# A change to a kernel

A Trainium2 kernel in raw Bass. Each change is traced through the code before it is run; then its result is given, and at the end why.

## The inputs

From the reference program:

~~~python
D_MODEL = 1024
BATCH = 1
SEQ = 256
DEPTH = 2
MIX_WIDTH = D_MODEL
HEAD_DIM = 64
ATTN_WIDTH = D_MODEL // 2
N_Q_HEADS = ATTN_WIDTH // HEAD_DIM
N_KV_HEADS = N_Q_HEADS // 4
KV_WIDTH = N_KV_HEADS * HEAD_DIM
WINDOW = 128
BLOCK = 128
ROPE_THETA = 500000.0
ROPE_DIM = HEAD_DIM // 4
CONV_WIDTH = D_MODEL // 4
CONV_K = 3
POOL_WIDTH = D_MODEL // 4
POOL_WINDOWS = (2, 4, 8, 16)
POOL_GROUP = POOL_WIDTH // len(POOL_WINDOWS)
IN_WIDTH = ATTN_WIDTH + 2 * KV_WIDTH + 3 * CONV_WIDTH + POOL_WIDTH
IN_SPLITS = (ATTN_WIDTH,
             ATTN_WIDTH + KV_WIDTH,
             ATTN_WIDTH + 2 * KV_WIDTH,
             ATTN_WIDTH + 2 * KV_WIDTH + CONV_WIDTH,
             ATTN_WIDTH + 2 * KV_WIDTH + 2 * CONV_WIDTH,
             ATTN_WIDTH + 2 * KV_WIDTH + 3 * CONV_WIDTH)
PEER_HEADS = 8
PEER_NKEYS = 128
PEER_EXPERTS = PEER_NKEYS * PEER_NKEYS
PEER_QDIM = 256
PEER_TOPK = 16
PEER_CHUNK = 128
EPS = 1e-6
MASK_VALUE = -1e30
DEPTH_2 = 1
MIX_WIDTH_2 = D_MODEL
def setup_inputs(seed=0):
    out = dict(first_inputs(seed))
    for name, value in second_inputs(seed + 1).items():
        if name != "x":
            out[name + "_2"] = value
    return out
def setup_inputs(seed=0):
    import zlib
    import numpy as np
    out = dict(_drawn_inputs(seed))
    spreads = {}
    factors = {'norm1_g': 3.465,
     'norm2_g': 3.67,
     'q_norm_g': 8.0,
     'k_norm_g': 8.0,
     'attn_sink': 8.0,
     'mix_norm_w_2': 2.824,
     's5_lambda_re_2': 64.0,
     's5_lambda_im_2': 37.752,
     's5_log_dt_2': 38.032,
     's5_b_re_2': 52.384,
     's5_b_im_2': 52.056,
     's5_c_re_2': 54.224,
     's5_c_im_2': 52.008,
     'ssd_conv_b_2': 6.32,
     'ssd_d_2': 168.807,
     'ssd_norm_w_2': 4.289,
     'xa_norm_w_2': 8.0,
     'mem_norm_w_2': 8.0,
     'ffn_norm_w_2': 4.759,
     'ffn_conv_b_2': 33.946,
     'final_norm_w_2': 21.977}
    for name, (base, spread) in spreads.items():
        noise = np.random.default_rng([zlib.crc32(name.encode()), seed]).standard_normal(out[name].shape)
        drawn = base * np.exp(spread * noise) if base else spread * noise
        out[name] = __import__('jax').numpy.asarray(drawn.astype(out[name].dtype))
    for name, factor in factors.items():
        out[name] = (out[name] * factor).astype(out[name].dtype)
    return out
~~~

## The kernel

This version passes the check below. Parts that the changes do not touch are left out, as marked.

~~~python
import math
from contextlib import ExitStack
import concourse.bass as bass
from concourse import mybir
ALU = mybir.AluOpType
ACT = mybir.ActivationFunctionType
F32 = mybir.dt.float32
F32R = mybir.dt.float32r
I32 = mybir.dt.int32
U32 = mybir.dt.uint32
AX_X = mybir.AxisListType.X
P = 128
T = 256
TT = T // P
D = 1024
KD = D // P
DEPTH = 2
EPS = 1e-6
NEG = -1e30
SLOTS = 8
HIGHS = 4
U_PARAMS, N_PARAMS = 0, 2
U_ADA, N_ADA = 2, 16
U_IN, N_IN = 18, 14
U_ADB, N_ADB = 32, 32
U_OUT, N_OUT = 64, 8
U_WQ, N_WQ = 72, 16
U_EXP, N_EXP = 88, 256
PER_LAYER = U_EXP + N_EXP
# ... lines 30 to 39 left out
L_N1, L_N2, L_BADA, L_QG, L_KG, L_CONV, L_PSC, L_SINK = 0, 8, 16, 64, 65, 66, 72, 74
L_COLS = 90
# ... lines 42 to 47 left out
W_CW, W_CB, W_SN, W_SD, W_UD = _cols(56), _cols(14), _cols(6), _cols(6), _cols(2)
W_FW, W_FB = _cols(66), _cols(22)
W_LR, W_LI, W_DT = _cols(8), _cols(8), _cols(8)
W_DTB, W_ALOG = _cols(12), _cols(12)
W_COLS = _at
_at = 0
C_ID, C_ONE, C_BLK, C_ROT, C_TRI, C_CAUS = (_cols(128) for _ in range(6))
# ... lines 55 to 60 stand in the diff
    if i < 2 * AHEAD:
        return i if i < 2 else 2 * i - 2 - i % 2
    if i < 4 * AHEAD - 2:
        return 4 * ((i - 2 * AHEAD) // 2) + 4 + i % 2
    return i
def layer_stream(layer):
    first = layer * PER_LAYER
    parts = [("params", U_PARAMS, N_PARAMS), ("ada", U_ADA, N_ADA), ("in", U_IN, N_IN),
             ("adb", U_ADB, N_ADB - HOISTED), ("out", U_OUT, N_OUT), ("wq", U_WQ, N_WQ)]
# ... lines 70 to 77 stand in the diff
def hoisted_units(layer):
    own = [(layer * PER_LAYER + U_ADB + i, 16 + i) for i in range(N_ADB - HOISTED, N_ADB)]
    after = (layer + 1) * PER_LAYER
    rest = [(after + U_ADA + i, i) for i in range(N_ADA)] + [(after + U_ADB + i, 16 + i) for i in range(N_ADB - HOISTED)]
    return own + rest if layer + 1 < DEPTH else own
PLACES = [layer_stream(layer) for layer in range(DEPTH)]
STREAM = [u for units, _ in PLACES for u in units] + list(range(BASE2, UNITS))
STARTS = [sum(len(units) for units, _ in PLACES[:n]) for n in range(DEPTH + 1)]
# ... lines 86 to 88 left out
    def mark(self, ins, name):
        self.n[name] = self.n.get(name, 0) + 1
        ins.then_inc(self.sems(name), 1)
# ... lines 92 to 94 left out
    def wait(self, name, value):
        self.eng.wait_ge(self.sems(name), value)
def program(nc, wstream, consts, mixconst, crow, xT, memT, pos, vec2, s5b, s5c, wglu, wdt, out):
    ctx = ExitStack()
    with ctx:
        def sb(name, shape, dt=F32):
            return ctx.enter_context(nc.sbuf_tensor(name, shape, dt))
        def two(name, shape):
            at = -(-nc.sbuf_base // 32) * 32
# ... lines 104 to 107 left out
        def rounded(at, *shape):
            return nc.alloc_sbuf_tensor_at(f"part_at_{at}", [P, *shape], F32R, offset=arena_at + 4 * at)[:, :, :]
        RING, RING_LO = two("ring", [P, SLOTS, D])
        H, H_LO = two("normed", [P, KD, T])
        WK, WK_LO = two("work", [P, 2, D])
        HOT = nc.alloc_sbuf_tensor_at("one_hots", [P, HIGHS, D], F32, offset=-(-nc.sbuf_base // 32) * 32)
        RING_HI = sb("ring_hi", [P, HIGHS, D], F32R)
        H32 = WK[:, :, :].rearrange("p a (k t) -> p (a k) t", t=T)
        STAGE = HOT[:, HIGHS - 1, :].rearrange("p (s c) -> p s c", s=2)
        H_HI = sb("normed_hi", [P, KD, T], F32R)
        X = sb("residual", [P, KD, T])
        CST = sb("consts_sb", [P, C_COLS])
        LV = sb("layer_vectors", [P, L_COLS])
        PK = sb("pool_and_keys", [P, 512])
        MOD = sb("modulation", [P, 48])
# ... lines 123 to 128 stand in the diff
        CROW_KEPT = nc.dram_tensor("c_row_kept", (P, D), F32, kind="Internal").ap()
        RAW = [PK[:, 0:512], RS[:, 0:2, :].rearrange("p a t -> p (a t)"), J[:, 0:2, :].rearrange("p a t -> p (a t)")]
        loaded = [ctx.enter_context(nc.semaphore(f"loaded{i}")) for i in range(SLOTS)]
        units_used = ctx.enter_context(nc.semaphore("units_used"))
        pool_of = [ctx.enter_context(nc.semaphore(f"stage{i}")) for i in range(120)]
        named = {}
        def S(name):
            if name not in named:
                named[name] = pool_of[len(named)]
            return named[name]
# ... lines 139 to 144 left out
        def col(t, c):
            return t[:, c:c + 1]
        ident = CST[:, C_ID:C_ID + P]
        ones = CST[:, C_ONE:C_ONE + P]
        blk64 = CST[:, C_BLK:C_BLK + P]
        rot = CST[:, C_ROT:C_ROT + P]
# ... lines 151 to 155 left out
        class Arena:
# ... lines 157 to 172 left out
            def split(self, *shape):
# ... lines 174 to 177 left out
        def stream(sp, base, u0, u1):
            for n in range(base + u0, base + u1):
                sp.wait_ge(units_used, n - (SLOTS - 1))
                sp.dma_start(RING[:, n % SLOTS, :], wstream[STREAM[n]]).then_inc(loaded[n % SLOTS], 16)
        def arrived(eng, base, u):
            eng.wait_ge(loaded[u % SLOTS], base * (16 // SLOTS) + 16 * (u // SLOTS + 1))
        def used(base, u):
            return base + (u + 1)
        class Tiles:
            def __init__(self):
                self.n = 0
            def bank(self, pe):
                return self.bank_after(pe, "bank_emptied")
            def bank_after(self, pe, emptied):
                if self.n >= 4:
                    pe.wait_ge(S(emptied), self.n - 3)
                self.n += 1
                return 2 + (self.n - 1) % 4
            def linear(self, pe, base, u0, n, hi, lo, s0):
                for i in range(n):
                    b = self.bank(pe)
                    pe.wait_ge(S("split"), s0 + i + 1)
                    unit_product(pe, PS[:, b, 0:T], u0 + i, hi, lo).then_inc(units_used, 1)
        def parts_of(u):
            return RING_HI[:, u % HIGHS, :], RING_LO[:, u % SLOTS, :]
        def unit_product(pe, dst, u, hi, lo):
            w_hi, w_lo = parts_of(u)
            for k in range(KD):
                o = slice(k * P, (k + 1) * P)
                pe.matmul(dst, w_hi[:, o], hi[:, k, :], start=(k == 0), stop=False)
                pe.matmul(dst, w_hi[:, o], lo[:, k, :], start=False, stop=False)
                mm = pe.matmul(dst, w_lo[:, o], hi[:, k, :], start=False, stop=(k == KD - 1))
            return mm
# ... lines 211 to 219 left out
        def split_high(act, base, u, fresh):
            arrived(act.eng, base, u)
            if not fresh:
                act.eng.wait_ge(units_used, base + (u - HIGHS + 1))
# ... lines 224 to 228 left out
        def operand_high(act, hi, full, n, ready, name):
            for k in range(n):
                act.wait(ready, k + 1)
# ... lines 232 to 236 left out
        class Drain:
            def __init__(self, eng):
                self.eng, self.n = eng, 0
            def __call__(self):
                self.n += 1
                return 2 + (self.n - 1) % 4
        def norm_squares(act, src, sq, name):
            act(nc.scalar.activation(sq, src, ACT.Square), name + "_squares")
        def norm_sum(pe, sq, n, name, bank=1):
# ... lines 246 to 249 left out
        def norm_inverse(v, width, name, bank=1):
# ... lines 251 to 284 left out
        with nc.Block() as block:
            @block.sync
            def _(sp):
                sp.dma_start(CST[:, :], consts).then_inc(S("inputs"), 16)
                sp.dma_start(X[:, :, :], xT).then_inc(S("inputs"), 16)
                sp.dma_start(posi, pos).then_inc(S("inputs"), 16)
                for u in range(SLOTS):
                    sp.dma_start(RING[:, u, :], wstream[STREAM[u]]).then_inc(loaded[u], 16)
# ... lines 293 to 298 stand in the diff
                reduce_angle(v, red, ang, tmp)
                quarter_turn(v, red2, red, tmp)
            @block.scalar
            def _(sc):
                act = Steps(sc, S)
                act.wait("angle", 10)
                act(sc.activation(COSSIN[:, 0, :], red2, ACT.Sin), "tables")
                act(sc.activation(COSSIN[:, 1, :], red, ACT.Sin), "tables")
        end_of_block()
        at = {}
        for layer in range(DEPTH):
            base = STARTS[layer]
            place = PLACES[layer][1]
            S_ADA, S_IN, S_ADB, S_OUT, S_WQ, S_EXP = (place[n] for n in ("ada", "in", "adb", "out", "wq", "exp"))
            S_END = S_EXP + N_EXP
            a = Arena()
            CROW = a(D)
            MASK = a(512)
# ... lines 317 to 323 stand in the diff
            VP = a(2, 2, P)
            CU = a(2, T + 2)
            CY = a(2, T)
# ... lines 327 to 343 stand in the diff
                def _(pool):
                    pool.memset(VP, 0.0).then_inc(S("cleared"), 1)
                    pool.memset(CU, 0.0).then_inc(S("cleared"), 1)
                    pool.memset(PU, 0.0).then_inc(S("cleared"), 1)
                @block.tensor
                def _(pe):
# ... lines 350 to 408 stand in the diff
                    arrived(sc, base, 0)
                    sc.activation(LV[:, :], RING[:, 0, 0:L_COLS], ACT.Copy).then_inc(units_used, 1)
                    arrived(sc, base, 1)
                    sc.activation(PK[:, :], RING[:, 1, 0:512], ACT.Copy).then_inc(units_used, 1)
                    norm_squares(act, X[:, :, :], SQ, "n1")
                    norm_root(act, "n1")
                    if layer == 0:
                        act.wait("c_row", 16)
                        act(sc.activation(CROW, CROW, ACT.Silu), "c_act")
# ... lines 418 to 447 stand in the diff
                def _(dve):
                    v = Steps(dve, S)
                    dve.wait_ge(units_used, base + N_PARAMS)
# ... lines 451 to 469 stand in the diff
                    for i in range(HIGHS):
# ... lines 471 to 517 stand in the diff
                        v(dve.tensor_scalar(CY[:, i, :], CU[:, i, 0:T], w[0], None, ALU.mult), "conv")
# ... lines 519 to 525 stand in the diff
                        hi = T + 16 - lo
                        v(dve.tensor_tensor(dst[:, :, lo:hi], src[:, :, lo - m:hi - m], src[:, :, lo + n:hi + n],
                                            ALU.add), "pool")
                    for g, src in enumerate((P2, P4, P8, P16)):
# ... lines 530 to 575 stand in the diff
            Q = a(16, T)
            KS = a(32, P)
            V16 = a(32, 16)
            I16 = a(32, 16, dt=U32)
# ... lines 580 to 594 left out
            with nc.Block() as block:
                @block.sync
                def _(sp):
                    stream(sp, base, S_WQ + SLOTS, S_EXP)
                    def spill(p):
                        sp.wait_ge(S("ahead_gelu"), p + 1)
                        sp.dma_start(SPILL[layer, p], STAGE[:, p % 2, :]).then_inc(S(f"spilled{p % 2}"), 16)
# ... lines 602 to 606 left out
                    for q in range(2):
                        sp.wait_ge(S(f"spilled{q}"), 16 * (AHEAD // 2))
                @block.tensor
                def _(pe):
# ... lines 611 to 613 left out
                    def keys(h):
# ... lines 615 to 617 left out
                        for m in range(4):
                            tt, half = m // 2, m % 2
# ... lines 620 to 622 left out
                    for h in range(8):
                        for i in (2 * h, 2 * h + 1):
                            b = tiles.bank_after(pe, "q_copied")
                            pe.wait_ge(S("split"), i + 1)
                            unit_product(pe, PS[:, b, 0:T], S_WQ + i, H_HI, H_LO).then_inc(units_used, 1)
# ... lines 628 to 631 left out
                    def ahead():
                        for p in range(AHEAD):
                            if p >= 2:
                                pe.wait_ge(S("ahead_gelu"), p - 1)
                            for e in range(2):
                                u = S_EXP + 2 * p + e
                                arrived(pe, base, u)
                                for k in range(KD):
# ... lines 640 to 642 left out
                                    if k == KD - 1:
                                        mm.then_inc(units_used, 1)
                                    yield
                    first = ahead()
# ... lines 647 to 667 left out
                def _(sc):
# ... lines 669 to 674 left out
                    nxt = Drain(sc)
# ... lines 676 to 679 left out
                    for i in range(N_WQ):
                        sc.wait_ge(units_used, used(base, S_WQ + i))
# ... lines 682 to 688 left out
                    def ahead_gelu(p):
                        sc.wait_ge(units_used, used(base, S_EXP + 2 * p + 1))
# ... lines 691 to 792 left out
            with nc.Block() as block:
# ... lines 794 to 799 left out
                def _(sp):
                    def reload(p):
                        if p >= 3:
                            sp.wait_ge(S("weighted"), p - 2)
# ... lines 804 to 894 left out
                def _(dve):
                    def low(i, r):
                        dve.wait_ge(S("high"), r * SLOTS + (i + 1 - V0))
                        dve.tensor_tensor(RING_LO[:, i % SLOTS, :], RING[:, i % SLOTS, :],
                                          RING_HI[:, i % HIGHS, :].bitcast(F32), ALU.subtract).then_inc(S("split"), 1)
# ... lines 900 to 966 left out
        base = STARTS[DEPTH]
# ... lines 968 to 977 left out
        there, a.at = a.at, here
        SYQ = a(6, T)
        mix_at = a.at
        MIX = a(8, T)
        a.at = max(a.at, there)
# ... lines 983 to 988 left out
        there, a.at = a.at, here
        SQ = a(KD, T)
        a.at = there
# ... lines 992 to 1005 left out
        MIX_LO = rounded(mix_at, 8, T)
        with nc.Block() as block:
# ... lines 1008 to 1079 left out
                pe.wait_ge(S("bank_emptied"), tiles.n)
# ... lines 1081 to 1105 left out
            def _(sc):
# ... lines 1107 to 1121 left out
                nxt = Drain(sc)
# ... lines 1123 to 1144 left out
                for i in range(14):
                    act.wait("convolved", i + 1)
                    act.mark(sc.activation(XC[:, i, :], XC[:, i, :], ACT.Silu,
                                           bias=V2[:, W_CB + i:W_CB + i + 1]), "xbc")
# ... lines 1149 to 1165 left out
            def _(dve):
# ... lines 1167 to 1242 left out
                nxt = Drain(dve)
# ... lines 1244 to 1275 left out
                v(dve.tensor_copy(LAST, PS[:, b, 24:48].rearrange("p (a b) -> p a b", a=2)), "bank_emptied")
# ... lines 1277 to 1301 left out
                    v(dve.tensor_copy(CB[:, g, :], PS[:, nxt(), 0:384]), "bank_emptied")
# ... lines 1303 to 1341 left out
                v.mark(dve.tensor_copy(MIX_HI2[:, 2:8, :], MIX[:, 2:8, :]), "mix_low")
# ... lines 1343 to 1357 left out
                    v.mark(dve.tensor_tensor(X[:, i, :], PS[:, nxt(), 0:T], X[:, i, :], ALU.add), "bank_emptied")
# ... lines 1359 to 1361 left out
        a.at = keep
        MEM = a(8, T)
        MN, MN_LO, MN_HI = a.split(8, T)
        SQ, SQ2 = a(8, T), a(8, T)
# ... lines 1366 to 1369 left out
        MX, NMX, SUM = a(8), a(8), a(8)
        PTX = a(4, 2, T)
        with nc.Block() as block:
# ... lines 1373 to 1425 left out
            def _(sc):
# ... lines 1427 to 1436 left out
                nxt = Drain(sc)
# ... lines 1438 to 1448 left out
                for h in range(4):
                    act.wait("maxed", h + 1)
                    for qt in range(TT):
                        i = 2 * h + qt
                        act.mark(sc.activation(EX[:, i, :], PS[:, h % 2, qt * T:(qt + 1) * T], ACT.Exp,
                                               bias=NMX[:, i:i + 1], scale=1.0 / 16, accum_out=SUM[:, i:i + 1]), "exps")
# ... lines 1455 to 1460 left out
            def _(dve):
# ... lines 1462 to 1483 left out
                nxt = Drain(dve)
# ... lines 1485 to 1488 left out
                    v(dve.tensor_copy(PTX[:, h, :, :].rearrange("p a b -> p (a b)"), PS[:, nxt(), :]), "bank_emptied")
                for c in range(8):
                    v.wait("attended", c + 1)
                    v(dve.tensor_copy(OX[:, c, :], PS[:, nxt(), 0:T]), "bank_emptied")
# ... lines 1493 to 1497 left out
                    v.mark(dve.tensor_tensor(X[:, i, :], PS[:, nxt(), 0:T], X[:, i, :], ALU.add), "bank_emptied")
# ... lines 1499 to 1501 left out
        a.at = keep
        SQ = a(KD, T)
# ... lines 1504 to 1506 left out
        with nc.Block() as block:
# ... lines 1508 to 1543 left out
            def _(sc):
# ... lines 1545 to 1551 left out
                for f in range(N_FF):
# ... lines 1553 to 1557 left out
                    act(sc.activation(CV[:, f % 2, :], CV[:, f % 2, :], ACT.Silu,
                                      bias=V2[:, W_FB + f:W_FB + f + 1]), "silu")
# ... lines 1560 to 1622 left out
    for qt in range(TT):
# ... lines 1624 to 1634 left out
def kernel(**inputs):
# ... lines 1636 to 1647 left out
    for l in range(DEPTH):
# ... lines 1649 to 1653 left out
        pv[:, L_QG] = np.tile(g["q_norm_g"][l], 2)
# ... lines 1655 to 1664 left out
        ada = g["w_ada"][l].T.reshape(N_ADA + N_ADB, P, D)
# ... lines 1666 to 1699 left out
    for at, name in ((W_MIX, "mix_norm_w_2"), (W_XA, "xa_norm_w_2"), (W_MEM, "mem_norm_w_2"),
                     (W_FFN, "ffn_norm_w_2"), (W_SN, "ssd_norm_w_2"), (W_CB, "ssd_conv_b_2"),
                     (W_UD, "s5_d_2"), (W_FB, "ffn_conv_b_2")):
# ... lines 1703 to 1739 left out
~~~

## The check

Each version is built for the chip and then run in the instruction-level simulator with its race detector on. The run must end, and the outputs must be finite and agree with the reference within bounds. A version can fail by a data race, a semaphore race, a deadlock, NaN or inf, wrong values, a read of memory that it has not written, or a refusal by the build. The simulator fills memory that was never written with NaN and refuses most reads of bytes that still belong to an earlier tile.

## Change 1, to the kernel above

~~~diff
--- before.py
+++ after.py
@@ -55,6 +55,7 @@
 C_IOTA, C_I16, C_INV = _cols(128), _cols(16), _cols(1)
 C_COLS = _at
 C_MASK, C_CNT = 0, 512
+IN_ORDER = (4, 0, 1, 2, 3) + tuple(range(5, N_IN))
 HOISTED = 8
 HOIST_AT = 14
 def expert_unit(i):
@@ -70,8 +71,9 @@
     units, place = [], {}
     for name, u, n in parts:
         place[name] = len(units)
-        if layer == 0 or name not in ("ada", "adb"):
-            units += range(first + u, first + u + n)
+        order = IN_ORDER if name == "in" else range(n)
+        if name != "adb" and (layer == 0 or name != "ada"):
+            units += [first + u + i for i in order]
     place["exp"] = len(units)
     units += [first + U_EXP + expert_unit(i) for i in range(N_EXP)]
     return units, place
@@ -123,6 +125,7 @@
         S1G = sb("scale_gain", [P, 16])
         RS = sb("rstd", [P, 3, T])
         COSSIN = sb("rope", [P, 2, T])
+        EPS_COL = sb("eps", [P, 1])[:, :]
         J = sb("routes", [P, 3, T])
         PS = ctx.enter_context(nc.psum_tensor("banks", [P, 8, 512], F32))
         SPILL = nc.dram_tensor("spill", (DEPTH, AHEAD, P, 512), F32, kind="Internal").ap()
@@ -293,6 +296,7 @@
             @block.vector
             def _(dve):
                 v = Steps(dve, S)
+                v.mark(dve.memset(EPS_COL, EPS), "eps")
                 v.wait("inputs", 48)
                 v(dve.tensor_copy(posf, posi), "pos")
                 v(dve.tensor_scalar(ang, posf, invf, None, ALU.mult), "pos")
@@ -317,7 +321,8 @@
             INV_CNT = a(2, T)
             Z = a(14, T)
             SQ = a(KD, T)
-            QSQ, QVAR, QN, QR, QT = (a(5, T) for _ in range(5))
+            QSQ, QSTD, QN, QR = (a(5, T) for _ in range(4))
+            QT = a(2, T)
             SC = a(16, T)
             MX, NMX, ESK, SUM = a(16), a(16), a(16), a(16)
             PT = a(8, 2, T)
@@ -327,17 +332,36 @@
             PU, P2, P4, P8, P16 = (a(2, T + 16) for _ in range(5))
             PL = a(2, T)
             MIX, MIX_LO, MIX_HI = a.split(8, T)
+            late = a(D)
+            ADB = [SQ[:, 0:4, :].rearrange("p a b -> p (a b)"), SQ[:, 4:8, :].rearrange("p a b -> p (a b)"), late]
+            N_LATE = N_ADB - HOISTED if layer == 0 else 0
             with nc.Block() as block:
                 @block.sync
                 def _(sp):
                     if layer == 0:
                         sp.dma_start(CROW, crow).then_inc(S("c_row"), 16)
                     sp.dma_start(AR[:, D:2 * D], mixconst).then_inc(S("mix_consts"), 16)
+                    def late_unit(k):
+                        if k < N_LATE:
+                            if k >= 3:
+                                sp.wait_ge(S("modulated"), k - 2)
+                            sp.dma_start(ADB[k % 3], wstream[layer * PER_LAYER + U_ADB + k])\
+                                .then_inc(S(f"late{k % 3}"), 16)
                     if layer == 0:
                         stream(sp, base, SLOTS, S_IN)
                         sp.wait_ge(S("c_act"), 1)
                         sp.dma_start(CROW_KEPT, CROW).then_inc(S("c_row_kept"), 16)
-                    stream(sp, base, max(SLOTS, S_IN if layer == 0 else 0), S_WQ + SLOTS)
+                    stream(sp, base, max(SLOTS, S_IN if layer == 0 else 0), S_OUT + 4)
+                    sp.wait_ge(S("n1_sum"), 1)
+                    for k in range(3):
+                        late_unit(k)
+                    stream(sp, base, S_OUT + 4, S_OUT + 8)
+                    for k in range(3, 8):
+                        late_unit(k)
+                    for i in range(N_OUT):
+                        stream(sp, base, S_WQ + i, S_WQ + i + 1)
+                        late_unit(8 + 2 * i)
+                        late_unit(9 + 2 * i)
                     if layer == 0:
                         sp.wait_ge(S("c_row_kept"), 16)
                 @block.gpsimd
@@ -350,59 +374,104 @@
                     pe.wait_ge(units_used, base + N_PARAMS)
                     norm_sum(pe, SQ, KD, "n1")
                     pe.wait_ge(S("h_low"), KD)
-                    tiles = Tiles()
-                    tiles.linear(pe, base, S_IN, N_IN, H_HI, H_LO, 0)
-                    pe.wait_ge(S("qk_squares"), 1)
-                    for i in range(5):
-                        b = tiles.bank(pe)
-                        pe.matmul(PS[:, b, 0:T], blk64, QSQ[:, i, :], start=True, stop=True)\
+                    def unit(i):
+                        if i >= 4:
+                            pe.wait_ge(S("z_copied"), i - 3)
+                        pe.wait_ge(S("split"), i + 1)
+                        unit_product(pe, PS[:, 2 + i % 4, 0:T], S_IN + i, H_HI, H_LO).then_inc(units_used, 1)
+                    def qk_sum(i):
+                        pe.wait_ge(S("qk_squares"), i + 1)
+                        if i >= 2:
+                            pe.wait_ge(S("qk_std"), i - 1)
+                        pe.matmul(PS[:, 6 - 6 * (i % 2), 0:T], blk64, QSQ[:, i, :], start=True, stop=True)\
                             .then_inc(S("qk_sums"), 1)
-                    pe.wait_ge(S("qk_normed"), 2)
-                    for i in range(5):
-                        b = tiles.bank(pe)
-                        pe.matmul(PS[:, b, 0:T], rot, QN[:, i, :], start=True, stop=True)\
+                    def rotate(i):
+                        pe.wait_ge(S("qk_normed"), i + 1)
+                        if i == 1:
+                            pe.wait_ge(S("qk_std"), 5)
+                        if i >= 2:
+                            pe.wait_ge(S("rot_taken"), i - 1)
+                        pe.matmul(PS[:, 7 - i % 2, 0:T], rot, QN[:, i, :], start=True, stop=True)\
                             .then_inc(S("qk_rotated"), 1)
-                    b = tiles.bank(pe)
-                    for kt in range(TT):
-                        mm = pe.transpose(PS[:, b, kt * P:(kt + 1) * P], Z[:, 5, kt * P:(kt + 1) * P], ident)
-                    mm.then_inc(S("v_turned"), 1)
-                    pe.wait_ge(S("qk_roped"), 1)
-                    for hh in range(8):
+                    def turn_values():
+                        pe.wait_ge(S("z_copied"), 6)
+                        for kt in range(TT):
+                            mm = pe.transpose(PS[:, 1, kt * P:(kt + 1) * P], Z[:, 5, kt * P:(kt + 1) * P], ident)
+                        mm.then_inc(S("v_turned"), 1)
+                    def score(hh):
                         j, half = hh // 2, hh % 2
                         rows = slice(64 * half, 64 * half + 64)
-                        b = tiles.bank(pe)
+                        pe.wait_ge(S("qk_roped"), j + 2)
+                        if hh == 0:
+                            pe.wait_ge(S("qk_std"), 5)
+                        if hh == 1:
+                            pe.wait_ge(S("v_padded"), 2)
+                        if hh >= 2:
+                            pe.wait_ge(S("score_taken"), hh - 1)
                         for qt in range(TT):
-                            mm = pe.matmul(PS[:, b, qt * T:(qt + 1) * T], QR[rows, j, qt * P:(qt + 1) * P],
-                                           QR[rows, 4, :], start=True, stop=True)
+                            mm = pe.matmul(PS[:, hh % 2, qt * T:(qt + 1) * T], QR[rows, j + 1, qt * P:(qt + 1) * P],
+                                           QR[rows, 0, :], start=True, stop=True)
                         mm.then_inc(S("scored"), 1)
-                    pe.wait_ge(S("pooled"), 1)
-                    for i in range(2):
-                        b = tiles.bank(pe)
-                        pe.matmul(PS[:, b, 0:T], PK[:, i * P:(i + 1) * P], PL[:, i, :], start=True, stop=True)\
-                            .then_inc(S("pool_mixed"), 1)
-                    at["pool"] = tiles.n
-                    pe.wait_ge(S("probs"), 1)
-                    for hh in range(8):
-                        b = tiles.bank(pe)
+                    unit(0)
+                    for i in range(5):
+                        unit(i + 1)
+                        qk_sum(i)
+                    unit(6)
+                    turn_values()
+                    rotate(0)
+                    for i in range(1, 5):
+                        unit(6 + i)
+                        rotate(i)
+                    for i in range(3):
+                        unit(11 + i)
+                        score(2 * i)
+                        score(2 * i + 1)
+                    score(6)
+                    score(7)
+                    def turn_probs(hh):
+                        pe.wait_ge(S("probs"), hh // 4 + 1)
+                        if hh < 4:
+                            pe.wait_ge(S("z_copied"), N_IN)
+                        else:
+                            pe.wait_ge(S("probs_taken"), hh - 3)
                         for kt in range(TT):
                             for qt in range(TT):
-                                mm = pe.transpose(PS[:, b, kt * T + qt * P:kt * T + (qt + 1) * P],
+                                mm = pe.transpose(PS[:, 2 + hh % 4, kt * T + qt * P:kt * T + (qt + 1) * P],
                                                   SC[:, 2 * hh + qt, kt * P:(kt + 1) * P], ident)
                         mm.then_inc(S("probs_turned"), 1)
-                    at["attended"] = tiles.n
-                    pe.wait_ge(S("v_padded"), 1)
-                    pe.wait_ge(S("bank_emptied"), tiles.n)
-                    for j in range(4):
-                        b = tiles.bank(pe)
+                    def attend(j):
+                        pe.wait_ge(S("probs_taken"), 2 * j + 2)
+                        if j < 2:
+                            pe.wait_ge(S("score_taken"), 8)
+                        else:
+                            pe.wait_ge(S("mix_low"), j - 1)
                         for n in range(4):
                             half, kt = n // 2, n % 2
-                            mm = pe.matmul(PS[:, b, 0:T], VP[:, kt, half, :], PT[:, 2 * j + half, kt, :],
+                            mm = pe.matmul(PS[:, j % 2, 0:T], VP[:, kt, half, :], PT[:, 2 * j + half, kt, :],
                                            start=(n == 0), stop=(n == 3))
                         mm.then_inc(S("attended"), 1)
-                    pe.wait_ge(S("conv_mixed"), 2)
-                    pe.wait_ge(S("bank_emptied"), tiles.n)
-                    pe.wait_ge(S("mix_low"), 5)
-                    tiles.linear(pe, base, S_OUT, N_OUT, MIX_HI, MIX_LO, N_IN)
+                    for hh in range(4):
+                        turn_probs(hh)
+                    pe.wait_ge(S("pooled"), 1)
+                    pe.wait_ge(S("qk_std"), 5)
+                    pe.wait_ge(S("rot_taken"), 5)
+                    for i in range(2):
+                        pe.matmul(PS[:, 6 + i, 0:T], PK[:, i * P:(i + 1) * P], PL[:, i, :], start=True, stop=True)\
+                            .then_inc(S("pool_mixed"), 1)
+                    attend(0)
+                    attend(1)
+                    for hh in range(4, 8):
+                        turn_probs(hh)
+                    attend(2)
+                    attend(3)
+                    pe.wait_ge(S("mix_low"), 8)
+                    for i in range(N_OUT):
+                        if i < 4:
+                            pe.wait_ge(S("probs_taken"), 5 + i)
+                        else:
+                            pe.wait_ge(S("x_mixed"), i - 3)
+                        pe.wait_ge(S("split"), N_IN + i + 1)
+                        unit_product(pe, PS[:, 2 + i % 4, 0:T], S_OUT + i, MIX_HI, MIX_LO).then_inc(units_used, 1)
                 @block.scalar
                 def _(sc):
                     act = Steps(sc, S)
@@ -418,30 +487,56 @@
                     for i in range(HIGHS):
                         split_high(act, base, S_IN + i, True)
                     operand_high(act, H_HI, H, KD, "n1_applied", "h_high")
-                    nxt = Drain(sc)
+                    def standard(i):
+                        act.wait("qk_sums", i + 1)
+                        act.mark(sc.activation(QSTD[:, i, :], PS[:, 6 - 6 * (i % 2), 0:T], ACT.Sqrt,
+                                               bias=EPS_COL, scale=1.0 / 64), "qk_std")
                     for i in range(N_IN):
                         sc.wait_ge(units_used, used(base, S_IN + i))
-                        b = nxt()
-                        act.mark(sc.activation(Z[:, i, :], PS[:, b, 0:T], ACT.Copy), "bank_emptied")
+                        if i < 5:
+                            act.mark(sc.activation(QSQ[:, i, :], PS[:, 2 + i % 4, 0:T], ACT.Square), "qk_squares")
+                        act.mark(sc.activation(Z[:, i, :], PS[:, 2 + i % 4, 0:T], ACT.Copy), "z_copied")
                         if i + HIGHS < N_IN:
                             split_high(act, base, S_IN + i + HIGHS, False)
-                    act.wait("bank_emptied", N_IN)
-                    act(sc.activation(QSQ, Z[:, 0:5, :], ACT.Square), "qk_squares")
-                    act.wait("qk_inverse", 1)
-                    act(sc.activation(QVAR, QVAR, ACT.Sqrt), "qk_rstd")
-                    act.wait("maxes", 2)
-                    act(sc.activation(ESK, ESK, ACT.Exp), "sink_exp")
-                    for i in range(16):
-                        act.mark(sc.activation(SC[:, i, :], SC[:, i, :], ACT.Exp, bias=NMX[:, i:i + 1],
-                                               accum_out=SUM[:, i:i + 1]), "exps")
+                        if 2 <= i < 7:
+                            standard(i - 2)
+                        if i == 7:
+                            act.wait("v_turned", 1)
+                            act.wait("cleared", 3)
+                            vt = PS[:, 1, 0:T].rearrange("p (k h d) -> p k h d", k=2, h=2)
+                            act.mark(sc.activation(VP[:, :, 0, 0:64], vt[:, :, 0, :], ACT.Copy), "v_padded")
+                            act.mark(sc.activation(VP[:, :, 1, 64:128], vt[:, :, 1, :], ACT.Copy), "v_padded")
+                    def exponentials(g):
+                        act.wait("maxes", 2 * g + 2)
+                        act.mark(sc.activation(ESK[:, 8 * g:8 * g + 8], ESK[:, 8 * g:8 * g + 8], ACT.Exp), "sink_exp")
+                        for i in range(8 * g, 8 * g + 8):
+                            act.mark(sc.activation(SC[:, i, :], SC[:, i, :], ACT.Exp, bias=NMX[:, i:i + 1],
+                                                   accum_out=SUM[:, i:i + 1]), "exps")
+                    exponentials(0)
+                    exponentials(1)
                     for i in range(HIGHS):
                         split_high(act, base, S_OUT + i, False)
+                    def probs_copy(hh):
+                        act.wait("probs_turned", hh + 1)
+                        act.mark(sc.activation(PT[:, hh, :, :].rearrange("p a b -> p (a b)"), PS[:, 2 + hh % 4, :],
+                                               ACT.Copy), "probs_taken")
+                    def attended_high(j):
+                        act.wait("attended", j + 1)
+                        act.mark(sc.activation(MIX_HI[:, j, :], PS[:, j % 2, 0:T], ACT.Copy), "mix_high")
+                    for hh in range(4):
+                        probs_copy(hh)
                     act.wait("conv_mixed", 2)
-                    act.wait("bank_emptied", at["pool"])
-                    act.mark(sc.activation(MIX_HI[:, 4:8, :], MIX[:, 4:8, :], ACT.Copy), "mix_high")
-                    for j in range(4):
-                        act.wait("bank_emptied", at["attended"] + j + 1)
-                        act.mark(sc.activation(MIX_HI[:, j, :], MIX[:, j, :], ACT.Copy), "mix_high")
+                    act.mark(sc.activation(MIX_HI[:, 4:6, :], MIX[:, 4:6, :], ACT.Copy), "side_high")
+                    for i in range(2):
+                        act.wait("pool_mixed", i + 1)
+                        act.mark(sc.activation(MIX_HI[:, 6 + i, :], PS[:, 6 + i, 0:T], ACT.Copy,
+                                               scale=LV[:, L_PSC + i:L_PSC + i + 1]), "side_high")
+                    attended_high(0)
+                    attended_high(1)
+                    for hh in range(4, 8):
+                        probs_copy(hh)
+                    attended_high(2)
+                    attended_high(3)
                     for i in range(HIGHS, N_OUT):
                         split_high(act, base, S_OUT + i, False)
                 @block.vector
@@ -451,19 +546,18 @@
                     norm_inverse(v, D, "n1")
                     if layer == 0:
                         v.wait("c_act", 1)
-                    def modulation(u0, n, c):
-                        for i in range(n if layer == 0 else 0):
-                            u = u0 + i
+                        for i in range(N_ADA):
+                            u = S_ADA + i
                             arrived(dve, base, u)
                             dve.tensor_tensor_reduce(RING[:, u % SLOTS, :], RING[:, u % SLOTS, :], CROW, 1.0, 0.0,
-                                                     ALU.mult, ALU.add, MOD[:, c + i:c + i + 1])\
-                                .then_inc(units_used, 1)
-                    modulation(S_ADA, N_ADA, 0)
-                    ready = 16
-                    if layer == 0:
+                                                     ALU.mult, ALU.add, MOD[:, i:i + 1]).then_inc(units_used, 1)
                         dve.wait_ge(units_used, used(base, S_ADA + N_ADA - 1))
-                    else:
-                        ready = 40
+                    def modulation(k0, k1):
+                        for k in range(k0, min(k1, N_LATE)):
+                            dve.wait_ge(S(f"late{k % 3}"), 16 * (k // 3 + 1))
+                            v.mark(dve.tensor_tensor_reduce(ADB[k % 3], ADB[k % 3], CROW, 1.0, 0.0, ALU.mult, ALU.add,
+                                                            MOD[:, 16 + k:17 + k]), "modulated")
+                    ready = 16 if layer == 0 else 40
                     v(dve.tensor_tensor(MOD[:, 0:ready], MOD[:, 0:ready], LV[:, L_BADA:L_BADA + ready], ALU.add), "mod")
                     v(dve.tensor_scalar(S1G[:, 0:8], MOD[:, 8:16], 1.0, None, ALU.add), "mod")
                     v(dve.tensor_tensor(S1G[:, 0:8], S1G[:, 0:8], LV[:, L_N1:L_N1 + 8], ALU.mult), "mod")
@@ -471,47 +565,68 @@
                         split_low(v, S_IN + i, i)
                     norm_apply(v, H[:, :, :], X[:, :, :], S1G[:, 0:8], MOD[:, 0:8], "n1")
                     operand_low(v, H_LO, H, H_HI, KD, "h_high", "h_low")
-                    for i in range(HIGHS, N_IN):
+                    def low(i):
                         split_low(v, S_IN + i, i)
-                    dve.wait_ge(units_used, used(base, S_IN + N_IN - 1))
-                    modulation(S_ADB, 3, 16)
-                    nxt = Drain(dve)
-                    nxt.n = N_IN
-                    v.n["bank_emptied"] = N_IN
-                    for i in range(5):
-                        v.wait("qk_sums", i + 1)
-                        v(dve.tensor_scalar(QVAR[:, i, :], PS[:, nxt(), 0:T], 1.0 / 64, EPS, ALU.mult, ALU.add),
-                          "bank_emptied")
-                    v(dve.reciprocal(QVAR, QVAR), "qk_inverse")
-                    modulation(S_ADB + 3, 2, 19)
-                    v.wait("qk_rstd", 1)
-                    v(dve.scalar_tensor_tensor(QN[:, 0:4, :], Z[:, 0:4, :], LV[:, L_QG:L_QG + 1], QVAR[:, 0:4, :],
-                                               ALU.mult, ALU.mult), "qk_normed")
-                    v(dve.scalar_tensor_tensor(QN[:, 4, :], Z[:, 4, :], LV[:, L_KG:L_KG + 1], QVAR[:, 4, :],
-                                               ALU.mult, ALU.mult), "qk_normed")
-                    v(dve.tensor_tensor(QR, QN, COSSIN[:, 0:1, :].to_broadcast([P, 5, T]), ALU.mult), "qk_cos")
-                    modulation(S_ADB + 5, 1, 21)
-                    for i in range(5):
+                    def qk_norm(i):
+                        gain = L_KG if i == 0 else L_QG
+                        v.wait("qk_std", i + 1)
+                        v(dve.reciprocal(QSTD[:, i, :], QSTD[:, i, :]), "qk_inverse")
+                        v(dve.scalar_tensor_tensor(QN[:, i, :], Z[:, i, :], LV[:, gain:gain + 1], QSTD[:, i, :],
+                                                   ALU.mult, ALU.mult), "qk_normed")
+                        v.mark(dve.tensor_tensor(QR[:, i, :], QN[:, i, :], COSSIN[:, 0, :], ALU.mult), "qk_cos")
+                    def qk_rope(i):
                         v.wait("qk_rotated", i + 1)
-                        v(dve.tensor_tensor(QT[:, i, :], PS[:, nxt(), 0:T], COSSIN[:, 1, :], ALU.mult),
-                          "bank_emptied")
-                    v(dve.tensor_tensor(QR, QR, QT, ALU.add), "qk_roped")
-                    v.wait("v_turned", 1)
-                    v.wait("cleared", 3)
-                    b = nxt()
-                    vt = PS[:, b, 0:T].rearrange("p (k h d) -> p k h d", k=2, h=2)
-                    v(dve.tensor_copy(VP[:, :, 0, 0:64], vt[:, :, 0, :]), "v_padded")
-                    v(dve.tensor_copy(VP[:, :, 1, 64:128], vt[:, :, 1, :]), "bank_emptied")
-                    v.wait("mix_consts", 16)
-                    modulation(S_ADB + 6, 2, 22)
-                    for hh in range(8):
+                        v(dve.tensor_tensor(QT[:, i % 2, :], PS[:, 7 - i % 2, 0:T], COSSIN[:, 1, :],
+                                            ALU.mult), "rot_taken")
+                        v.wait("qk_cos", i + 1)
+                        v.mark(dve.tensor_tensor(QR[:, i, :], QR[:, i, :], QT[:, i % 2, :], ALU.add), "qk_roped")
+                    def take_score(hh):
                         v.wait("scored", hh + 1)
                         v(dve.scalar_tensor_tensor(SC[:, 2 * hh:2 * hh + 2, :].rearrange("p a b -> p (a b)"),
-                                                   PS[:, nxt(), :], 0.125, MASK, ALU.mult, ALU.add), "bank_emptied")
-                    v(dve.tensor_reduce(MX, SC, AX_X, ALU.max), "max")
-                    v(dve.tensor_tensor(MX, MX, LV[:, L_SINK:L_SINK + 16], ALU.max), "max")
-                    v(dve.tensor_scalar(NMX, MX, -1.0, None, ALU.mult), "maxes")
-                    v(dve.tensor_tensor(ESK, LV[:, L_SINK:L_SINK + 16], MX, ALU.subtract), "maxes")
+                                                   PS[:, hh % 2, :], 0.125, MASK, ALU.mult, ALU.add), "score_taken")
+                        v.mark(dve.tensor_reduce(MX[:, 2 * hh:2 * hh + 2], SC[:, 2 * hh:2 * hh + 2, :], AX_X, ALU.max),
+                               "max")
+                    def maxes(g):
+                        o, s = slice(8 * g, 8 * g + 8), slice(L_SINK + 8 * g, L_SINK + 8 * g + 8)
+                        v.wait("max", 9 * g + 4)
+                        v(dve.tensor_tensor(MX[:, o], MX[:, o], LV[:, s], ALU.max), "max")
+                        v.mark(dve.tensor_scalar(NMX[:, o], MX[:, o], -1.0, None, ALU.mult), "maxes")
+                        v.mark(dve.tensor_tensor(ESK[:, o], LV[:, s], MX[:, o], ALU.subtract), "maxes")
+                        v.n["max"] += 4
+                    def probabilities(g):
+                        o = slice(8 * g, 8 * g + 8)
+                        v.wait("exps", 8 * g + 8)
+                        v.wait("sink_exp", g + 1)
+                        v(dve.tensor_tensor(SUM[:, o], SUM[:, o], ESK[:, o], ALU.add), "soft")
+                        v(dve.reciprocal(SUM[:, o], SUM[:, o]), "soft")
+                        v.mark(dve.tensor_tensor(SC[:, o, :], SC[:, o, :], SUM[:, o].unsqueeze(2).to_broadcast([P, 8, T]),
+                                                 ALU.mult), "probs")
+                    low(4)
+                    low(5)
+                    low(6)
+                    qk_norm(0)
+                    low(7)
+                    qk_norm(1)
+                    low(8)
+                    qk_norm(2)
+                    low(9)
+                    low(10)
+                    qk_norm(3)
+                    low(11)
+                    qk_rope(0)
+                    low(12)
+                    qk_norm(4)
+                    qk_rope(1)
+                    low(13)
+                    qk_rope(2)
+                    qk_rope(3)
+                    qk_rope(4)
+                    v.wait("mix_consts", 16)
+                    for hh in range(4):
+                        take_score(hh)
+                    maxes(0)
+                    v.wait("cleared", 3)
+                    v.wait("z_copied", 12)
                     v(dve.tensor_tensor(CU[:, :, 1:T + 1], Z[:, 10:12, :], Z[:, 6:8, :], ALU.mult), "conv")
                     for i in range(2):
                         w = [LV[:, L_CONV + 2 * n + i:L_CONV + 2 * n + i + 1] for n in range(3)]
@@ -519,7 +634,12 @@
                         for n in (1, 2):
                             v(dve.scalar_tensor_tensor(CY[:, i, :], CU[:, i, n:n + T], w[n], CY[:, i, :],
                                                        ALU.mult, ALU.add), "conv")
-                        v(dve.tensor_tensor(MIX[:, 4 + i, :], CY[:, i, :], Z[:, 8 + i, :], ALU.mult), "conv_mixed")
+                        v.mark(dve.tensor_tensor(MIX[:, 4 + i, :], CY[:, i, :], Z[:, 8 + i, :], ALU.mult), "conv_mixed")
+                    for hh in range(4, 8):
+                        take_score(hh)
+                    maxes(1)
+                    probabilities(0)
+                    v.wait("z_copied", 14)
                     v(dve.tensor_copy(PU[:, :, 8:8 + T], Z[:, 12:14, :]), "pool")
                     for dst, src, lo, m, n in ((P2, PU, 1, 1, 0), (P4, P2, 2, 1, 1), (P8, P4, 4, 2, 2),
                                                (P16, P8, 8, 4, 4)):
@@ -530,46 +650,39 @@
                         r = slice(64 * (g % 2), 64 * (g % 2) + 64)
                         v(dve.tensor_tensor(PL[r, g // 2, :], src[r, g // 2, 8:8 + T], INV_CNT[r, g // 2, :],
                                             ALU.mult), "pool")
-                    v(dve.tensor_tensor(PL, PL, Z[:, 12:14, :], ALU.subtract), "pooled")
-                    for i in range(2):
-                        v.wait("pool_mixed", i + 1)
-                        v(dve.tensor_scalar(MIX[:, 6 + i, :], PS[:, nxt(), 0:T], LV[:, L_PSC + i:L_PSC + i + 1],
-                                            None, ALU.mult), "bank_emptied")
-                    modulation(S_ADB + 8, 16, 24)
-                    v.wait("exps", 16)
-                    v.wait("sink_exp", 1)
-                    v(dve.tensor_tensor(SUM, SUM, ESK, ALU.add), "soft")
-                    v(dve.reciprocal(SUM, SUM), "soft")
-                    v(dve.tensor_tensor(SC, SC, SUM.unsqueeze(2).to_broadcast([P, 16, T]), ALU.mult), "probs")
-                    for hh in range(8):
-                        v.wait("probs_turned", hh + 1)
-                        v(dve.tensor_copy(PT[:, hh, :, :].rearrange("p a b -> p (a b)"), PS[:, nxt(), :]),
-                          "bank_emptied")
-                    if layer == 0:
-                        dve.wait_ge(units_used, used(base, S_ADB + N_ADB - HOISTED - 1))
-                        v(dve.tensor_tensor(MOD[:, 16:40], MOD[:, 16:40], LV[:, L_BADA + 16:L_BADA + 40], ALU.add),
-                          "mod")
-                    v(dve.tensor_scalar(S1G[:, 8:16], MOD[:, 32:40], 1.0, None, ALU.add), "mod")
-                    v(dve.tensor_tensor(S1G[:, 8:16], S1G[:, 8:16], LV[:, L_N2:L_N2 + 8], ALU.mult), "mod")
+                    v.mark(dve.tensor_tensor(PL, PL, Z[:, 12:14, :], ALU.subtract), "pooled")
+                    probabilities(1)
                     for i in range(HIGHS):
                         split_low(v, S_OUT + i, N_IN + i)
+                    modulation(0, 8)
+                    v.wait("side_high", 1)
+                    v.mark(dve.tensor_tensor(MIX_LO[:, 4:6, :], MIX[:, 4:6, :], MIX_HI[:, 4:6, :].bitcast(F32),
+                                             ALU.subtract), "side_low")
+                    for i in range(2):
+                        v.wait("side_high", i + 2)
+                        v.mark(dve.scalar_tensor_tensor(MIX_LO[:, 6 + i, :], PS[:, 6 + i, 0:T],
+                                                        LV[:, L_PSC + i:L_PSC + i + 1], MIX_HI[:, 6 + i, :].bitcast(F32),
+                                                        ALU.mult, ALU.subtract), "side_low")
                     for j in range(4):
-                        v.wait("attended", j + 1)
-                        v(dve.tensor_copy(MIX[:, j, :], PS[:, nxt(), 0:T]), "bank_emptied")
-                    v.wait("mix_high", 1)
-                    v.mark(dve.tensor_tensor(MIX_LO[:, 4:8, :], MIX[:, 4:8, :], MIX_HI[:, 4:8, :].bitcast(F32),
-                                             ALU.subtract), "mix_low")
-                    for j in range(4):
-                        v.wait("mix_high", j + 2)
-                        v.mark(dve.tensor_tensor(MIX_LO[:, j, :], MIX[:, j, :], MIX_HI[:, j, :].bitcast(F32),
+                        v.wait("mix_high", j + 1)
+                        v.mark(dve.tensor_tensor(MIX_LO[:, j, :], PS[:, j % 2, 0:T], MIX_HI[:, j, :].bitcast(F32),
                                                  ALU.subtract), "mix_low")
+                    if layer == 0:
+                        v.wait("modulated", 8)
+                        v(dve.tensor_tensor(MOD[:, 16:24], MOD[:, 16:24], LV[:, L_BADA + 16:L_BADA + 24], ALU.add), "mod")
                     for i in range(N_OUT):
                         if i + HIGHS < N_OUT:
                             split_low(v, S_OUT + i + HIGHS, N_IN + i + HIGHS)
                         dve.wait_ge(units_used, used(base, S_OUT + i))
-                        v.mark(dve.scalar_tensor_tensor(X[:, i, :], PS[:, nxt(), 0:T], col(MOD[:, 16:24], i),
-                                                        X[:, i, :], ALU.mult, ALU.add), "bank_emptied")
-                    v.wait("bank_emptied", nxt.n)
+                        v.mark(dve.scalar_tensor_tensor(X[:, i, :], PS[:, 2 + i % 4, 0:T], col(MOD[:, 16:24], i),
+                                                        X[:, i, :], ALU.mult, ALU.add), "x_mixed")
+                        modulation(8 + 2 * i, 10 + 2 * i)
+                    if layer == 0:
+                        v.wait("modulated", N_LATE)
+                        v(dve.tensor_tensor(MOD[:, 24:40], MOD[:, 24:40], LV[:, L_BADA + 24:L_BADA + 40], ALU.add), "mod")
+                    v(dve.tensor_scalar(S1G[:, 8:16], MOD[:, 32:40], 1.0, None, ALU.add), "mod")
+                    v(dve.tensor_tensor(S1G[:, 8:16], S1G[:, 8:16], LV[:, L_N2:L_N2 + 8], ALU.mult), "mod")
+                    v.wait("x_mixed", N_OUT)
             end_of_block()
             a = Arena()
             SQ = a(KD, T)
~~~

### Trace

1. The diff in order.
   - `IN_ORDER` puts projection unit 4 (keys) first. `layer_stream` drops `adb` from both layers' streams.
   - `EPS_COL` is a new [P,1] buffer, with a memset in the set-up block.
   - Arena: `QVAR` becomes `QSTD`, `QT` shrinks to two tiles, `late = a(D)` is added, and `ADB` aliases `SQ` twice plus `late`.
   - Sync queue: `late_unit` DMAs with semaphores `late0..2` and `modulated`; the ring stream is cut into pieces.
   - PE: `unit`, `qk_sum`, `rotate`, `score`, `turn_probs`, `attend` use fixed banks 0, 1, 2-5, 6, 7.
   - ACT: `z_copied`, `qk_squares`, `qk_std`, `v_padded`, split exponentials, `probs_taken`, `mix_high`, `side_high`.
   - DVE: `qk_norm`, `qk_rope`, `take_score`, `maxes(g)`, `probabilities(g)`, `low`, `modulation`, `side_low`, `mix_low`, `x_mixed`.

2. Stream arithmetic. Does removing `adb` break `arrived`, which needs bases divisible by 8? Layer 0 has 2+16+14+8+16+256 = 312 units, layer 1 has 2+14+8+16+256 = 296, so the bases are 0, 312, 608, all multiples of 8. The indices `S_IN`=18, `S_OUT`=32, `S_WQ`=40 hold in layer 0. The first block streams through `S_WQ + 7`, and the next begins at `S_WQ + SLOTS`. No gap.

3. Order of the projections. Product 0 is the key tile, 1..4 are queries, 5 is values. `gain = L_KG if i == 0`, `QR[rows, j + 1, ...]` and `QR[rows, 0, :]` match that order. Tiles 6..13 keep their meaning. Consistent.

4. Space. `QT` gives back 3*256 floats and `late` takes 1024, so the arena grows by 256 floats, 1 KiB, plus 4 bytes for `EPS_COL`. The arena's size stands in left-out lines, so no total can be formed; the growth is small.

5. Late weights. Could `ADB[0]` land over `SQ` while PE still reads it? The queue waits for `n1_sum` of 1, which by its use is the sum's completion; the increment itself is left out. Unit 3 reuses slot 0 after `modulated` 1, unit 8 waits 6, unit 23 waits 21. Each `late` semaphore has one DMA in flight, as the Trainium skill's page "DMA: Bandwidth & Descriptors" advises, and DVE waits 16*(k//3+1). Unit 23 needs `modulated` 21, and DVE's trip i=6 supplies up to 22 before trip 7 waits on it. The schedule closes there.

6. Banks. `qk_sum` uses 6, 0, 6, 0, 6, and from i=2 waits `qk_std` i-1. `rotate` uses 7, 6, 7, 6, 7; i=1 waits `qk_std` 5. `score(0)` on bank 0 waits `qk_std` 5, and `score(1)` on bank 1 waits `v_padded` 2. `attend(0)` waits `score_taken` 8. Pool mixing on banks 6 and 7 waits `rot_taken` 5 and `qk_std` 5. Each bank's previous reader is named.

7. Projection banks 2-5. `unit(4)` waits `z_copied` 1; the square of the same bank was issued just before on ACT. The skill page "PSUM — Partial Sum Buffer" calls the ScalarE queue strict FIFO, so both reads precede that increment. `turn_probs(0)` waits `z_copied` 14.

8. Operands. `EPS_COL` is written by DVE in the set-up block, before this block. The ACT `bias` and `scale` are [P,1] columns. Each new DVE instruction takes at most one PSUM tensor. Legal.

9. The semaphore `max`, counted. `take_score` issues one `v.mark(dve.tensor_reduce(...), "max")`. `mark` is printed as `self.n[name] = self.n.get(name, 0) + 1` and `ins.then_inc(self.sems(name), 1)`, so one real increment each. Four trips make the value 4. `maxes(0)` runs `v.wait("max", 9 * 0 + 4)`, which 4 meets. Its `tensor_tensor` to `MX` adds one: value 5, Python count 5. Then `v.n["max"] += 4` makes the Python count 9 while the hardware semaphore stays at 5.

10. Does that added 4 stand for real increments? Trips hh=4..7 mark four more: hardware 9, Python 13. `maxes(1)` runs `v.wait("max", 9 * 1 + 4)`, a wait for 13. `wait` is printed as `self.eng.wait_ge(self.sems(name), value)`, so it takes the literal 13, not an adjusted number.

11. Could another instruction raise `max` by four? `NMX` and `ESK` mark `maxes`, a different name. The ACT code marks `sink_exp`, `exps`, `probs_taken`, `mix_high`, `side_high`. The PE code increments `scored`, `probs_turned`, `attended` and others, never `max`. The sync and Pool queues do not either. The old two-step use of `max` is removed. Even the whole block would give only 8 reductions plus 2 `tensor_tensor`, 10 in all, and the second `tensor_tensor` stands behind the wait itself. Value 9 is the ceiling, and 13 is out of reach.

12. Who depends on DVE there? It stops before `probabilities(0)`, so `probs` never reaches 1. PE has issued all scores and stops in `turn_probs(0)`. ACT finishes `exponentials(0)` and stops in `exponentials(1)` on `maxes` 4, having only 2. Sync halts in the late units on `modulated`, since `modulation(0, 8)` comes later on DVE. All queues stand still in layer 0.

13. Does the run reach that wait? `take_score(4..7)` need `scored` 5..8. PE's `score(4)` waits `score_taken` 3, and `score(6)` waits 5; DVE supplies both. `unit(13)` needs `split` 14 from `low(13)`, which is before the scores on DVE. `z_copied` 12 comes from ACT without needing DVE beyond work that is before the scores. Nothing earlier stops it.

14. Weighing. The ring, bank and late-weight accesses close on the printed waits. The wait for 13 on a semaphore that can hold at most 9 is certain on every schedule, in layer 0, before any output is stored. The forecast is a hang, with DVE stuck in `maxes(1)`.

Verdict before the run: it deadlocks (chance of passing: 3 in 100).

### Result

The version deadlocked.

~~~text
DeadlockException: Deadlock detected!
simulate(): machine quiescent with 20 timeline(s) still parked — deadlock:
  Core 0: DVE waits for an instruction of its own.
  The program has branches, so an instruction said to be still to come may never run.
  Core 0: DVE is stuck at I-1395 (TensorTensor, kernel.py:592): stage49 (Sem158) is 9 and must be >= 13.
~~~

## Trying a fix

Steps 9 to 11 found it: DVE's stage49 is `max`, at 9 against 13. Remove the Python-only 4 and wait for `5 * g + 4`. The same slip: PE waits for `mix_low` 8, but only 4 marks exist; it needs `mix_low` 4 and `side_low` 3.

~~~diff
--- before.py
+++ after.py
@@ -465,5 +465,6 @@
                     attend(2)
                     attend(3)
-                    pe.wait_ge(S("mix_low"), 8)
+                    pe.wait_ge(S("side_low"), 3)
+                    pe.wait_ge(S("mix_low"), 4)
                     for i in range(N_OUT):
                         if i < 4:
@@ -589,9 +590,8 @@
                     def maxes(g):
                         o, s = slice(8 * g, 8 * g + 8), slice(L_SINK + 8 * g, L_SINK + 8 * g + 8)
-                        v.wait("max", 9 * g + 4)
+                        v.wait("max", 5 * g + 4)
                         v(dve.tensor_tensor(MX[:, o], MX[:, o], LV[:, s], ALU.max), "max")
                         v.mark(dve.tensor_scalar(NMX[:, o], MX[:, o], -1.0, None, ALU.mult), "maxes")
                         v.mark(dve.tensor_tensor(ESK[:, o], LV[:, s], MX[:, o], ALU.subtract), "maxes")
-                        v.n["max"] += 4
                     def probabilities(g):
                         o = slice(8 * g, 8 * g + 8)
~~~

`max` now counts 4, 5, 9, 10 both in Python and on the chip, so both groups pass. PE's output products wait for three `side_low` and four `mix_low` marks, which cover all eight tiles of `MIX_LO` and come before any DVE wait on those products. No buffer is added. The remaining risk is a race or wrong value in the later code that the deadlock kept from running, including left-out helpers. Chance of passing: 77 in 100.

The patched version passed the check.

The run confirms the two hunks together, but neither was run alone; the patched version was not run on a chip. The patch cures the fault: `probs` and the output products keep their order, and no overlap or part of the change is given up.

## Why change 1 failed

The rule is in the code: `mark` raises the Python count and the semaphore by one, while `wait` passes its value unchanged. Before the change no literal wait stood on `max`, and PE's wait for five `mix_low` marks met five. A mark moved to another name must leave the old name's wait.

A chip would hang too: the skill page on debugging hangs names unsatisfiable semaphore waits as a cause of kernel hangs.

The trace in hindsight. Steps 9 to 11 decided it, and the message confirms both numbers. One side remark is too wide: step 8 calls the ACT `scale` a [P,1] column, but `standard` passes `scale=1.0 / 64`, an immediate; this does not touch the verdict. The trace missed PE's wait on `mix_low`, which stands behind the first hang; the patched version mends both. Step 4 and the `n1_sum` part of step 5 rested on left-out lines. The result settles that DVE reaches `maxes(1)`, as step 13 held; the patched version shows that the simulator accepts the bank and late-weight schedule.

To carry over. When a change splits a step into groups or splits one semaphore into two, count the real increments under each name and compare them with every literal wait. A Python counter adjusted by hand adds nothing to the semaphore.
